# A change to a kernel

A Trainium2 kernel in raw Bass. Each change is traced through the code before it is run; then its result is given, and at the end why.

## The inputs

From the reference program:

~~~python
D_MODEL = 1024
BATCH = 1
SEQ = 512
DEPTH = 1
POOL_WINDOWS = (2, 4, 8, 16)
POOL_GROUPS = len(POOL_WINDOWS)
POOL_WIDTH = D_MODEL
POOL_GROUP = POOL_WIDTH // POOL_GROUPS
SGU_CHUNK = 128
SGU_WIDTH = D_MODEL
SGU_HEADS = 8
SGU_HEAD_DIM = SGU_WIDTH // SGU_HEADS
N_BRANCHES = 2
IN_WIDTH = POOL_WIDTH + 2 * SGU_WIDTH + N_BRANCHES * D_MODEL
D_FF = 2816
CONV_WIDTH = 3
PLE_DIM = 256
EPS = 1e-6
DEPTH_2 = 2
N_MIXERS = 2
A_HEADS = 16
A_KV_HEADS = 2
A_HEAD_DIM = 64
WINDOW = 128
BLOCK = 128
NUM_BUCKETS = 32
MAX_DISTANCE = 128
B_HEADS = 16
Q_LORA = 256
KV_LORA = 128
QK_NOPE = 64
QK_ROPE = 32
V_DIM = 64
ROPE_BASE = 10000.0
NEG = -1e30
N_A_LAYERS = (DEPTH_2 + 1) // 2
N_B_LAYERS = DEPTH_2 // 2
A_IN_COLS = (A_HEADS + 2 * A_KV_HEADS) * A_HEAD_DIM
B_IN_COLS = Q_LORA + KV_LORA + QK_ROPE
_drawn_inputs = setup_inputs
def setup_inputs(seed=0):
    out = dict(first_inputs(seed))
    for name, value in second_inputs(seed + 1).items():
        if name != "x":
            out[name + "_2"] = value
    return out
def setup_inputs(seed=0):
    import zlib
    import numpy as np
    out = dict(_drawn_inputs(seed))
    spreads = {}
    factors = {'sgu_norm': 8.0,
     'b_spatial': 3.188,
     'conv_b': 3.411,
     'ple_norm': 6.614,
     'a_q_gain_2': 6.822,
     'a_k_gain_2': 6.367,
     'a_sinks_2': 3.137,
     'b_q_norm_2': 8.0,
     'b_kv_norm_2': 5.158,
     'b_q_gain_2': 8.0,
     'b_k_gain_2': 7.998}
    for name, (base, spread) in spreads.items():
        noise = np.random.default_rng([zlib.crc32(name.encode()), seed]).standard_normal(out[name].shape)
        drawn = base * np.exp(spread * noise) if base else spread * noise
        out[name] = __import__('jax').numpy.asarray(drawn.astype(out[name].dtype))
    for name, factor in factors.items():
        out[name] = (out[name] * factor).astype(out[name].dtype)
    return out
~~~

## The kernel

This version passes the check below. Parts that the changes do not touch are left out, as marked.

~~~python
import math
from contextlib import ExitStack
import numpy as np
import concourse.bass as bass
from concourse import mybir
F32 = mybir.dt.float32
F32R = mybir.dt.float32r
BF16 = mybir.dt.bfloat16
I32 = mybir.dt.int32
ALU = mybir.AluOpType
ACT = mybir.ActivationFunctionType
AX = mybir.AxisListType
T, D, DFF = 512, 1024, 2816
EPS = 1e-6
# ... lines 15 to 26 left out
        self.events, self.vacant, self.latest, self.final = {}, {}, {}, False
    def at(self, name):
        if name in self.events:
            return self.events[name]
        assert not self.final, name
        return None, 0
# ... lines 33 to 40 left out
    def up(self, *names, free=None):
        self.n += self.step
        event = (self.sem, self.n)
        if not self.table.final:
            for name in names:
                assert name not in self.table.events, name
                self.table.events[name] = event
            for name in free if isinstance(free, list) else [free] if free else []:
                self.table.vacant.setdefault(name, []).append(event)
        self.table.latest[self.engine] = event
        return self.sem, self.step
# ... lines 52 to 54 left out
    def wait_ge(self, sem, value):
        if value and self.known.get(sem.name, 0) < value:
            self.known[sem.name] = value
            self.e.wait_ge(sem, value)
# ... lines 59 to 65 left out
        self.slots, self.home, self.before = list(slots), home, before
        self.holder, self.i = [None] * len(slots), -1
    def take(self, name):
        assert name not in self.home, name
        self.i = (self.i + 1) % len(self.slots)
        self.home[name], self.before[name] = self.slots[self.i], self.holder[self.i]
        self.holder[self.i] = name
        return name
    def part(self, k):
        other = Ring(self.slots[-k:], self.home, self.before)
        other.holder = self.holder[-k:]
        self.slots, self.holder, self.i = self.slots[:-k], self.holder[:-k], -1
        return other
# ... lines 79 to 90 left out
    def square(src, k, c0, w=256):
# ... lines 92 to 95 left out
        for h, (c0, n) in enumerate(THIRDS):
# ... lines 97 to 134 left out
        tiles.append(("bg", i, [(0, 2, 384, a["b_w_uq_2"][0][:, 384 * i:384 * i + 384]),
                                (768, 1, 512, a["b_w_ukv_2"][0][:, 512 * i:512 * i + 512])]))
# ... lines 137 to 142 left out
def order(tiles):
    steps, home, before = [], {}, {}
    banks, tmps = Ring(range(8), home, before), Ring(range(3), home, before)
# ... lines 146 to 149 left out
    def do(*step):
        steps.append(step)
# ... lines 152 to 159 left out
    def next_tile(name, i, ahead=2):
        n = now["use"]
        assert tiles[n][0:2] == (name, i), (tiles[n][0:2], name, i)
        now["use"] += 1
        while now["split"] <= min(n + ahead, NW - 1):
            split()
            load()
        return n
# ... lines 168 to 178 left out
    def dense(names, n, K, src, vi=0, base=0, kw=0, scaled=False, wide=False, ring=None):
        ready = hkeys() if src == "H" else pkeys()
# ... lines 181 to 191 left out
    def scale(names):
# ... lines 193 to 227 left out
    def norm_begin_twice(nver, R):
# ... lines 229 to 238 left out
        def third():
# ... lines 240 to 253 left out
        for h, (c0, n) in enumerate(THIRDS):
# ... lines 255 to 505 left out
def out_partial(name, src, bases, keys, ring, next_tile, norm_step, add_x, do, after=None, sums=None, late=8):
    units = [(j, c) for j in range(4) for c in range(8)]
    held = {}
    def run(n):
        for j, c in units[:n]:
            base = bases[j % len(bases)]
            if c == 0:
                held[j] = next_tile(name, j, 1)
            b = ring.take((name, j, c))
            do("dense", b, held[j], 0, 2, src, keys(), base, c)
            norm_step()
            add_x(c, b, 1.0)
            if j == 3:
                if after:
                    after(c)
                if c < late:
                    sums(c)
            if c == 7:
                do("used", held[j])
        del units[:n]
    return run
def attend_a_order(steps, banks, tmps, next_tile, norm_step, hkeys, pv, xv, h_new, h_pair, stats, add_x, do, dense):
# ... lines 528 to 547 left out
            do("used", tile[g])
# ... lines 549 to 569 left out
    def attended(c):
        q = 8 + c % 4
        pv[q] += 1
        do("pair", q, pv[q], "bank", ("a_o", c), ("a_v", 2 * c + 1), ("ao", (c - 4) // 2, 7) if c > 3 else None)
# ... lines 574 to 585 left out
    scored, turned, summed = banks.part(2), banks.part(2), banks.part(1)
    LT, LV, LO = 2, 3, 7
    out_units = out_partial("ao", "P", [8, 10], lambda: [("p", q, pv[q]) for q in range(16)], banks, next_tile,
                            norm_step, add_x, do, lambda c: h_pair(c, "ffn_norm2_2", 0), lambda c: stats(c, "s1"))
    for i in range(16 + LV):
# ... lines 591 to 609 left out
        if i >= LV:
            values(i - LV)
# ... lines 612 to 614 left out
        if i >= LV and (i - LV) % 2:
            attended((i - LV) // 2)
        if i >= LO:
            out_units(2)
        if i == 11:
            h_new("s1")
    for ring in (scored, turned, summed, products[0]):
        banks.join(ring)
    out_units(32)
def attend_b_order(banks, tmps, next_tile, norm_step, hkeys, h_new, h_pair, stats, add_x, do):
    do("b_begin")
    def latent(i, n):
        banks.take(("b_c", i))
        tmps.take(("t_bc", i))
        do("b_latent", i, n, hkeys())
        norm_step()
    n = next_tile("bkv", 0)
    latent(2, n)
    banks.take(("b_kr",))
# ... lines 634 to 657 stand in the diff
        if (u, g % 2) == (1, 1):
# ... lines 659 to 668 stand in the diff
        if c % 4 == 0:
            tile["out"] = next_tile("bo", (i, c // 4), 1)
        b = ("bo", i, c)
        banks.take(b)
        do("b_out", b, tile["out"], i, c)
        add_x(c, b, 1.0)
        if i:
            h_pair(c, "ffn_norm2_2", 8)
# ... lines 677 to 731 stand in the diff
    h_new("s3")
    for ring in (scored, turned, summed):
        banks.join(ring)
    tmps.join(third)
# ... lines 736 to 741 left out
def build(nc, a, out, ctx):
# ... lines 743 to 746 left out
    at, maybe = table.at, table.maybe
# ... lines 748 to 751 left out
    steps, home, before = order(tiles)
# ... lines 753 to 762 left out
    ident, ones = sb("ident", [128, 128]), sb("ones", [128, 128])
# ... lines 764 to 771 left out
    sm = sb("sm", [128, 320])
    ropt = sb("ropt", [128, 8, 64])
    smi = sb("smi", [128, 4], I32)
    nt = sb("nt", [128, 32])
# ... lines 776 to 778 left out
    gq_a, gk_a, gq_b, gk_b = sm[:, 5:6], sm[:, 6:7], sm[:, 7:8], sm[:, 8:9]
    lo = sm[:, 9:10]
    mhalf, most = sm[:, 11:12], sm[:, 12:13]
# ... lines 782 to 785 left out
    rs4 = sm[:, 132:136]
    kr2 = sm[:, 136:140]
    mneg, sums, small = sm[:, 160:192], sm[:, 192:224], sm[:, 224:320]
    BS = nc.dram_tensor("bias_scratch", (16, 4, 128, 256), F32, kind="Internal").ap()
    PS = nc.dram_tensor("pos_scratch", (T + 128,), I32, kind="Internal").ap()
    bank_full = signal("pe", "s_bank_full")
    w_hi, pair_hi, act_out = signal("act", "s_w_hi"), signal("act", "s_pair_hi"), signal("act", "s_act_out")
    w_lo, pair_lo, dve_out = signal("dve", "s_w_lo"), signal("dve", "s_pair_lo"), signal("dve", "s_dve_out")
    x_new = signal("dve", "s_x_new")
    w_lo_pool, pool_out = signal("pool", "s_w_lo_pool"), signal("pool", "s_pool_out")
    landed = {n: signal("dma", "d_" + n, 16) for n in (
        "x0", "x1", "par", "sm", "pos", "pos2", "rb", "ws", "p", "fill", "bw", "out", "bias0", "bias1", "raw0", "raw1")}
    def f(ap):
        return ap.bitcast(F32)
    def bank(name):
        return BANK[home[name]][:, :]
    def tmp(name):
        return TMP[:, home[name], 16:528]
# ... lines 804 to 844 left out
    SEG = [(0, 128), (128, 384), (384, 640), (640, 896)]
# ... lines 846 to 858 left out
    v_scale, v_shift, y_scale = pkf[:, 0:16], pkf[:, 16:32], pkf[:, 32:48]
    lat, lat2, rs4sq = pkf[:, 48:56], pkf[:, 56:64], pkf[:, 64:68]
    fac = [pkf[:, 112 + 16 * x:128 + 16 * x] for x in range(2)]
    ss, ny_v, ny_y = ([pkf[:, z + 16 * x:z + 16 + 16 * x] for x in range(2)] for z in (144, 208, 240))
    nmax = [pkf[:, 72 + 4 * x:76 + 4 * x] for x in range(2)]
    qts = [x.rearrange("p (n h d) -> p n h d", n=4, h=2) for x in (mflat(0, 3)[:, 0:768], mflat(0, 3)[:, 768:1536])]
    kts = [x.rearrange("p (n h d) -> p n h d", n=4, h=2) for x in (mflat(3, 6)[:, 0:768], mflat(3, 6)[:, 768:1536])]
    QK = [[(Hh[:, 4 + 2 * x + e, :], Hl[:, 4 + 2 * x + e, :]) for e in range(2)] for x in range(2)]
    PT = [[[pflat(W, 1536 + 1280 * y + z0, 1536 + 1280 * y + z1) for W in (Ph, Pl)]
# ... lines 868 to 877 left out
    sc_b = 96 ** -0.5
# ... lines 879 to 891 left out
    def pe_program(pe):
        mm, turn = pe.e.matmul, pe.e.transpose
# ... lines 894 to 897 left out
        def vacant(name):
            for event in vacated(name):
                pe.wait_ge(*event)
            return bank(name)
        def four(o, src, part=128):
            for n in range(4):
                last = turn(o[0:part, 128 * n:128 * n + 128], src(n), ident[:, :])
            return last
# ... lines 906 to 913 left out
        for kind, *s in steps:
# ... lines 915 to 945 left out
            elif kind == "dense_wide":
                names, n, vi, K, src, keys, base, c0 = s
# ... lines 948 to 1052 left out
            elif kind == "a_k_turn":
# ... lines 1054 to 1056 left out
                four(o, lambda n: kd[:, n, g, :, :].rearrange("p u d -> p (u d)")).then_inc(*bank_full.up(("a_kt", g)))
            elif kind == "a_q_turn":
# ... lines 1059 to 1061 left out
                four(o, lambda n: qt[:, n, 128 * hp:128 * hp + 128]).then_inc(*bank_full.up(("a_qt", g, hp)))
            elif kind == "a_scores":
# ... lines 1064 to 1069 left out
                for m in range(2):
# ... lines 1071 to 1075 left out
                    ins.then_inc(*bank_full.up(("a_s", h, m)))
            elif kind == "a_turns":
# ... lines 1078 to 1084 left out
                ins.then_inc(*bank_full.up(("a_t", h, m)))
            elif kind == "a_values":
# ... lines 1087 to 1098 left out
                ins.then_inc(*bank_full.up(("a_v", h)))
            elif kind == "b_latent":
# ... lines 1101 to 1104 left out
                cc = slice(0, 128) if i == 2 else slice(128 * i, 128 * i + 128)
# ... lines 1106 to 1108 left out
                ins.then_inc(*bank_full.up(("b_c", i)))
            elif kind == "b_kr":
                n, keys = s
                wh, wl = weights(n, 0)
                o = vacant(("b_kr",))
                for k in range(8):
                    pe.wait_ge(*at(keys[k]))
                    ins = mm3(o[0:32, :], wh[:, k, 128:160], wl[:, k, 128:160], Hh[:, k, :], Hl[:, k, :], k == 0, k == 7)
# ... lines 1117 to 1129 stand in the diff
                o = vacant(("b_krt",))
                pe.wait_ge(*at("b_kr_raw"))
                for n in range(4):
                    ins = turn(o[:, 32 * n:32 * n + 32], tmp(("t_kr",))[0:32, 128 * n:128 * n + 128], ident[0:32, 0:32])
                ins.then_inc(*bank_full.up(("b_krt",), free=("t_kr",)))
            elif kind == "b_unit":
# ... lines 1136 to 1140 left out
                    ins = project(o, weights(n, 0), 192 * x, 192, (2 * half, 2 * half + 1), 256, 2, (Ph, Pl),
                                  [("b_cT", 0), ("b_cT", 1)])
                else:
                    ins = project(o, weights(n, 1), 256 * x, 256, (2 * half, 2 * half + 1), 256, 1,
# ... lines 1145 to 1158 stand in the diff
                o = vacant(("b_s", h, part))
                pe.wait_ge(*at(("b_qT", h)))
                pe.wait_ge(*at(("b_kT", h)))
                for n, z in PARTS_B[part]:
                    L, qs = 128 * (n + 1), slice(128 * n, 128 * n + 128)
                    mm(o[:, z:z + L], ql[0:96, qs], kh[0:96, 0:L], start=True, stop=False)
                    mm(o[:, z:z + L], qh[0:96, qs], kl[0:96, 0:L], start=False, stop=False)
                    ins = mm(o[:, z:z + L], qh[0:96, qs], kh[0:96, 0:L], start=False, stop=True)
                ins.then_inc(*bank_full.up(("b_s", h, part)))
            elif kind == "b_turns":
                h, part = s
                E = EB[h % 3]
                o = vacant(("b_t", h, part))
                pe.wait_ge(*at(("b_scaled", h)))
                for i, (j, n) in enumerate(TURNED_B[part]):
                    ins = turn(o[:, 128 * i:128 * i + 128], E[n][:, 128 * j:128 * j + 128], ident[:, :])
                ins.then_inc(*bank_full.up(("b_t", h, part), free=[("t_e", 2), ("t_e", 3)] if (h, part) == (14, 2) else ()))
            elif kind == "b_values":
# ... lines 1177 to 1191 left out
                ins.then_inc(*bank_full.up(("b_v", h)))
            elif kind == "b_out":
# ... lines 1194 to 1202 left out
                ins.then_inc(*bank_full.up(b))
    def act_program(act):
        run = act.e.activation
        def vacant(name):
            for event in vacated(name):
                act.wait_ge(*event)
            return tmp(name)
# ... lines 1210 to 1212 left out
        for kind, *s in steps:
            if kind == "mark":
                table.alias((s[0], "act"), "act")
            elif kind == "split":
                n, _ = s
                for i, (x, y) in enumerate(halves(n)):
                    act.wait_ge(*at(("raw", n)))
                    if n > 2:
                        act.wait_ge(*at(("used", n - 3)))
# ... lines 1222 to 1289 left out
            elif kind == "v":
# ... lines 1291 to 1294 left out
                for q in range(2):
                    ins = run(vv[:, 256 * q:256 * q + 256], o[:, 256 * q:256 * q + 256], ACT.Gelu,
                              scale=rs4[:, 2 * half + q:2 * half + q + 1])
# ... lines 1298 to 1363 left out
            elif kind == "a_kv":
# ... lines 1365 to 1369 left out
                act.wait_ge(*at(("rs4", "a")))
# ... lines 1371 to 1376 left out
                ins.then_inc(*pair_hi.up(("a_v_hi", half)))
            elif kind == "a_q_out":
# ... lines 1379 to 1382 left out
                run(sq, o, ACT.Square, scale=rs4[:, b:b + 1]).then_inc(*act_out.up(("a_qsq", g, b)))
                if g:
                    act.wait_ge(*at(("a_qt", g - 1, 1)))
                run(qt[:, b, :], o, ACT.Copy, scale=rs4[:, b:b + 1]).then_inc(
                    *act_out.up(("a_q", g, b), free=("aq", g, b)))
            elif kind == "a_k_turn":
                g, = s
                act.wait_ge(*at(("a_kt", g)))
                run(Ph[:, g, :], bank(("a_kt", g)), ACT.Copy, scale=gk_a8).then_inc(*pair_hi.up(("a_kT_hi", g)))
            elif kind == "a_q_turn":
# ... lines 1393 to 1397 left out
                run(QT[c % 4][0], bank(("a_qt", g, hp)), ACT.Copy, scale=gq_a).then_inc(*pair_hi.up(("a_qT_hi", c)))
            elif kind == "a_exp":
# ... lines 1400 to 1405 left out
                run(es, nm, ACT.Exp, bias=sinkc[:, h:h + 1]).then_inc(*act_out.up(("a_exp", h)))
            elif kind == "a_pt":
# ... lines 1408 to 1412 left out
                run(Ph[:, q, 0:w], bank(("a_t", h, m))[:, 0:w], ACT.Copy).then_inc(*pair_hi.up(("a_pt_hi", h, m)))
            elif kind == "b_begin":
                all_gone(("norm", "b"))
            elif kind == "b_latent":
                i, _, _ = s
                g = gain("b_q_norm_2", i) if i < 2 else gain("b_kv_norm_2", 0)
                sq = vacant(("t_bc", i))
                act.wait_ge(*at(("b_c", i)))
                run(Ph[:, i, :], bank(("b_c", i)), ACT.Copy, scale=g).then_inc(*pair_hi.up(("b_cT_hi", i)))
                run(sq, bank(("b_c", i)), ACT.Square).then_inc(*act_out.up(("b_csq", i)))
            elif kind == "b_kr":
# ... lines 1424 to 1429 stand in the diff
                for n in range(4):
                    ins = run(kr[:, n, :], bank(("b_krt",))[:, 32 * n:32 * n + 32], ACT.Copy, scale=rs4[:, n:n + 1])
                ins.then_inc(*act_out.up("b_krn", free=("b_krt",)))
            elif kind == "b_unit":
                g, u, _ = s
                x, half = g % 2, u % 2
                tb = slice(2 * half, 2 * half + 2)
                o, t = bank(("b_u", g, u)), vacant(("t_bu", g, u))
                act.wait_ge(*at(("b_u", g, u)))
                if u < 2:
# ... lines 1440 to 1442 left out
                    if g > 1:
                        act.wait_ge(*at(("b_kt", 2 * g - 3)))
                    run(qts[x][:, tb, :, :].rearrange("p n h d -> p n (h d)"), src, ACT.Copy).then_inc(
                        *act_out.up(("b_uqk", g, u), free=("b_u", g, u)))
                else:
                    b4 = o.rearrange("p (n h d) -> p n h d", n=2, h=2)
                    run(t[:, 0:256].rearrange("p (m d) -> p m d", m=4), o.rearrange("p (m d) -> p m d", m=4)[:, :, 0:64],
                        ACT.Square).then_inc(*act_out.up(("b_usq", g, u)))
# ... lines 1451 to 1457 stand in the diff
                        n = 2 * half + q
                        dst = vB[g % 4][0][:, n, :].rearrange("p (h d) -> p h d", d=64)[:, 0:3:2, :]
# ... lines 1460 to 1473 stand in the diff
                if h > 3:
                    act.wait_ge(*at(("b_rsum", h - 4)))
                for part in (1, 2) if late else (0,):
                    act.wait_ge(*at(("b_max", h, part)))
                    for n, z in PARTS_B[part]:
                        ins = run(E[n], E[n], ACT.Exp, bias=nmax[h % 2][:, n:n + 1], scale=-1.0,
                                  accum_out=sums[:, y + n:y + n + 1])
                    ins.then_inc(*act_out.up(("b_exp", h, part)))
            elif kind == "b_pt_hi":
                h, part = s
                w = 128 * len(TURNED_B[part])
                act.wait_ge(*at(("b_t", h, part)))
                if h > 1:
                    act.wait_ge(*at(("b_v", h - 2)))
                run(PT[h % 2][part][0], bank(("b_t", h, part))[:, 0:w], ACT.Copy).then_inc(
                    *pair_hi.up(("b_pT_hi", h, part)))
            elif kind == "b_attended":
                c, = s
                act.wait_ge(*at(("b_v", 2 * c + 1)))
                run(OB[c][0], bank(("b_o", c)), ACT.Copy).then_inc(*pair_hi.up(("hb_hi", c)))
    def dve_program(dve):
        tt, ts, stt, copy, reduce = (dve.e.tensor_tensor, dve.e.tensor_scalar, dve.e.scalar_tensor_tensor,
                                     dve.e.tensor_copy, dve.e.tensor_reduce)
        rsqrts = []
        def vacant(name):
            for event in vacated(name):
                dve.wait_ge(*event)
            return tmp(name)
# ... lines 1502 to 1504 left out
        def rsqrt(dst, src, n, name, free=None):
# ... lines 1506 to 1509 left out
            ts(v, src, 1.0 / n, EPS, ALU.mult, ALU.add).then_inc(*dve_out.up((name, "mean"), free=free))
            root(dst, name)
        def root(dst, name):
            w = dst.shape[1]
            v, u = nt[:, 0:w], nt[:, 16:16 + w]
            dve.wait_ge(*at((name, "mean")))
            ts(u.bitcast(I32), v.bitcast(I32), 1, None, ALU.logical_shift_right).then_inc(*dve_out.up((name, "half")))
            dve.wait_ge(*at((name, "half")))
            ts(dst.bitcast(I32), u.bitcast(I32), -1.0, float(0x5F3759DF), ALU.mult, ALU.add).then_inc(
                *dve_out.up((name, 0)))
            for i in range(3):
                dve.wait_ge(*at((name, i)))
                tt(u, dst, dst, ALU.mult).then_inc(*dve_out.up((name, i, "y2")))
                dve.wait_ge(*at((name, i, "y2")))
                stt(u, u, -0.5, v, ALU.mult, ALU.mult).then_inc(*dve_out.up((name, i, "vy2")))
                dve.wait_ge(*at((name, i, "vy2")))
                stt(dst, u, 1.5, dst, ALU.add, ALU.mult).then_inc(*dve_out.up(name if i == 2 else (name, i + 1)))
# ... lines 1527 to 1531 left out
        def low_of(name, q, ver, src, hi, free):
            dve.wait_ge(*at(hi))
            tt(Pl[:, q, :], src, f(Ph[:, q, :]), ALU.subtract).then_inc(*pair_lo.up(("p", q, ver), free=free))
        for kind, *s in steps:
# ... lines 1536 to 1771 left out
            elif kind == "trig":
                TWO_PI = 2 * math.pi
                c1 = float(np.float32(6.28125))
# ... lines 1775 to 1854 left out
            elif kind == "a_q_norm":
# ... lines 1856 to 1861 left out
                tt(qv, qv, rq.unsqueeze(2).broadcast_to([128, 16, 64]), ALU.mult).then_inc(*dve_out.up(("a_qn", g)))
            elif kind == "a_k_turn":
                g, = s
                dve.wait_ge(*at(("a_kT_hi", g)))
                stt(Pl[:, g, :], bank(("a_kt", g)), gk_a8, f(Ph[:, g, :]), ALU.mult, ALU.subtract).then_inc(
                    *pair_lo.up(("a_kT", g), free=("a_kt", g)))
            elif kind == "a_q_turn":
# ... lines 1869 to 1872 left out
                stt(ql, bank(("a_qt", g, hp)), gq_a, f(qh), ALU.mult, ALU.subtract).then_inc(
                    *pair_lo.up(("a_qT", c), free=("a_qt", g, hp)))
            elif kind == "a_soft":
# ... lines 1876 to 1878 left out
                for m in range(2):
# ... lines 1880 to 1884 left out
                    for n in (2 * m, 2 * m + 1):
                        z0, z1 = SEG[n]
                        c0 = SEG[2 * m][0]
# ... lines 1888 to 1891 left out
                ts(nm, mx, -1.0, None, ALU.mult).then_inc(*dve_out.up(("a_nmax", h)))
            elif kind == "a_norm":
# ... lines 1894 to 1897 left out
                tt(sums_, sums_, es, ALU.add).then_inc(*dve_out.up(("a_sum", h)))
                dve.wait_ge(*at(("a_sum", h)))
                dve.e.reciprocal(sums_, sums_).then_inc(*dve_out.up(("a_rsum", h)))
            elif kind == "a_pt":
# ... lines 1902 to 1904 left out
                tt(Pl[:, q, 0:w], bank(("a_t", h, m))[:, 0:w], f(Ph[:, q, 0:w]), ALU.subtract).then_inc(
                    *pair_lo.up(("p", q, ver), free=("a_t", h, m)))
            elif kind == "b_begin":
                all_gone(("norm", "b"))
            elif kind == "b_latent":
# ... lines 1910 to 1913 left out
                stt(Pl[:, i, :], bank(("b_c", i)), g, f(Ph[:, i, :]), ALU.mult, ALU.subtract).then_inc(
                    *pair_lo.up(("b_cT", i), free=("b_c", i)))
            elif kind == "b_kr_turn":
                dve.wait_ge(*at("b_krn"))
                dve.wait_ge(*at("rotations"))
                tt(kr_t0, kr, kr, ALU.mult).then_inc(*dve_out.up("b_krsq"))
# ... lines 1920 to 1925 stand in the diff
                tt(kr_t1[:, :, 16:32], kr[:, :, 0:16], s_[:, :, 16:32], ALU.mult).then_inc(*dve_out.up("b_kr_products"))
# ... lines 1927 to 1958 stand in the diff
                at0 = 8 * (u // 2) + 4 * half
                src = tmp(("t_bu", g, u))[:, 0:384 if u < 2 else 256].rearrange("p (m d) -> p m d", m=4)
                dve.wait_ge(*at(("b_usq", g, u)))
                if g > 1:
                    dve.wait_ge(*at(("b_F", g - 2)))
                reduce(ss[g % 2][:, at0:at0 + 4], src, AX.X, ALU.add).then_inc(
                    *dve_out.up(("b_uss", g, u), free=("t_bu", g, u)))
                if u > 1:
                    b4 = bank(("b_u", g, u)).rearrange("p (n h d) -> p n h d", n=2, h=2)
                    dve.wait_ge(*at(("b_v_hi", g, u)))
                    for q in range(2):
                        n = 2 * half + q
                        hi, lo_ = (W[:, n, :].rearrange("p (h d) -> p h d", d=64)[:, 0:3:2, :] for W in vB[g % 4])
# ... lines 1972 to 1983 stand in the diff
                dve.wait_ge(*at(("b_F", h // 2)))
                dve.wait_ge(*at(("b_s", h, part)))
                if h > 1:
                    dve.wait_ge(*at(("b_exp", h - 2, 2)))
                if h > 2:
                    dve.wait_ge(*at(("b_t", h - 3, 2)))
                if h == 2:
                    for n in (3, 2):
                        for event in vacated(("t_e", n)):
                            dve.wait_ge(*event)
                for n, z in PARTS_B[part]:
                    L, i = 128 * (n + 1), 2 * n + h % 2
                    ins = dve.e.tensor_tensor_reduce(E[n], bank(("b_s", h, part))[:, z:z + L], maskb[:, 512 - L:512],
                                                     F[:, i:i + 1], most, ALU.add, ALU.min, nm[:, n:n + 1])
                ins.then_inc(*dve_out.up(("b_max", h, part), free=("b_s", h, part)))
            elif kind == "b_pt_lo":
                h, part = s
                w = 128 * len(TURNED_B[part])
                hi, lo_ = PT[h % 2][part]
                dve.wait_ge(*at(("b_pT_hi", h, part)))
                tt(lo_, bank(("b_t", h, part))[:, 0:w], f(hi), ALU.subtract).then_inc(
                    *pair_lo.up(("b_pT", h, part), free=("b_t", h, part)))
            elif kind == "b_sum":
                h, = s
                y = 4 * (h % 4)
                dve.wait_ge(*at(("b_exp", h, 2)))
                dve.e.reciprocal(sums[:, y:y + 4], sums[:, y:y + 4]).then_inc(*dve_out.up(("b_rsum", h)))
            elif kind == "b_attended":
                c, = s
                dve.wait_ge(*at(("hb_hi", c)))
                tt(OB[c][1], bank(("b_o", c)), f(OB[c][0]), ALU.subtract).then_inc(
                    *pair_lo.up(("hb", c), free=("b_o", c)))
    def pool_program(pool):
        memset, select, tt = pool.e.memset, pool.e.affine_select, pool.e.tensor_tensor
        for kind, *s in steps:
            if kind == "mark":
                table.alias((s[0], "pool"), "pool")
            elif kind == "consts":
                memset(ident[:, :], 0.0).then_inc(*pool_out.up("ident0"))
# ... lines 2023 to 2031 left out
                memset(maskb[:, :], 0.0).then_inc(*pool_out.up("maskb0"))
# ... lines 2033 to 2038 left out
                memset(TMP[:, :, 0:16], 0.0).then_inc(*pool_out.up("const"))
            elif kind == "split":
                n, low = s
                if low == "pool":
                    for i, (x, y) in enumerate(halves(n)):
                        pool.wait_ge(*at(("w_hi", n, i)))
                        pool.wait_ge(*at(("used", n - 3)))
                        tt(Wl[:, n % 3, x:y], RAW[:, n % 2, x:y], f(Wh[:, n % 3, x:y]), ALU.subtract).then_inc(
                            *w_lo_pool.up(*([("w_lo", n)] if i else [])))
            elif kind == "stats":
                nv, c, _ = s
                if c:
                    pool.wait_ge(*at(("sq_in", nv, c)))
                    pool.wait_ge(*at(("sq", nv, c - 1)))
                    tt(SQ, SQ, tmp(("t_sq", nv, c)), ALU.add).then_inc(
                        *pool_out.up(("sq", nv, c), free=("t_sq", nv, c)))
            elif kind == "stats2":
                c, _ = s
                if c:
                    pool.wait_ge(*at(("sq2_in", c)))
                    pool.wait_ge(*at(("sq2", c - 1)))
                    tt(SQ2, SQ2, tmp(("t_sq2", c)), ALU.add).then_inc(*pool_out.up(("sq2", c), free=("t_sq2", c)))
            elif kind == "v_norm":
                pool.wait_ge(*at("ws_landed"))
                select(out=wsp, in_=wsp, compare_op=ALU.is_ge, fill=0.0, base=0, pattern=[[0, 8], [-1, 128]],
                       channel_multiplier=1).then_inc(*pool_out.up("ws_masked"))
            elif kind == "bias_consts":
# ... lines 2066 to 2070 left out
                ins.then_inc(*pool_out.up("bounds"))
                memset(rb2[:, 16:32], 0.0).then_inc(*pool_out.up("rb_zero"))
            elif kind == "a_begin":
# ... lines 2074 to 2078 left out
                ins.then_inc(*pool_out.up("a_pad"))
            elif kind == "a_norm":
# ... lines 2081 to 2086 left out
                tt(v, v, rs[:, 1:4].unsqueeze(2).broadcast_to([128, 3, 256]), ALU.mult).then_inc(
                    *pool_out.up(("a_scaled", h)))
            elif kind == "b_begin":
# ... lines 2090 to 2094 left out
                ins.then_inc(*pool_out.up("b_pad"))
            elif kind == "b_rotate":
                g, = s
                q = qts[g % 2]
                t0 = pki[:, 128:384].bitcast(F32).rearrange("p (n h d) -> p n h d", n=4, h=2)
                t1, t2 = (x.rearrange("p (n h d) -> p n h d", n=4, h=2) for x in (krt[:, :], M[:, 7, 384:512]))
                c_, s_ = (table_of(0, i).unsqueeze(2).broadcast_to([128, 4, 2, 32]) for i in range(2))
                pool.wait_ge(*at("b_krot"))
                if g:
                    pool.wait_ge(*at(("b_rot", g - 1)))
# ... lines 2105 to 2107 left out
                tt(t1, q[:, :, :, 80:96], s_[:, :, :, 0:16], ALU.mult)
                tt(t2, q[:, :, :, 64:80], s_[:, :, :, 16:32], ALU.mult).then_inc(
                    *pool_out.up(("b_rot_products", g)))
                pool.wait_ge(*at(("b_rot_products", g)))
# ... lines 2112 to 2137 stand in the diff
                tt(kts[x][:, :, :, 64:96], krot.unsqueeze(2).broadcast_to([128, 4, 2, 32]),
                   rk_.unsqueeze(3).broadcast_to([128, 4, 2, 32]), ALU.mult)
                kf = kts[x].rearrange("p n h d -> p (n h) d")
                pool.wait_ge(*at(("b_uqk", g, 3)))
                tt(kf[:, :, 0:64], kf[:, :, 0:64], fk.unsqueeze(2).broadcast_to([128, 8, 64]), ALU.mult).then_inc(
                    *pool_out.up(("b_ks", g)))
            elif kind == "b_sum":
# ... lines 2145 to 2147 left out
                for n in range(4):
                    ins = tt(E[n], E[n], sums[:, y + n:y + n + 1].broadcast_to([128, 128 * (n + 1)]), ALU.mult)
                ins.then_inc(*pool_out.up(("b_scaled", h)))
    def out_m(i):
        return M[:, 2 * i:2 * i + 2, :].rearrange("p a b -> p (a b)").rearrange("p (n d) -> p n d", n=4)
    def sp_program(sp):
        dma = sp.e.dma_start
        pos = flat(a["positions_2"])
        for kind, *s in steps:
# ... lines 2157 to 2179 left out
            elif kind == "small_loads":
# ... lines 2181 to 2185 left out
                dma(smi[:, :], pos.rearrange("(n p) -> p n", p=128)).then_inc(*landed["sm"].up())
                dma(sinkc, a["a_sinks_2"].broadcast_to([128, 16])).then_inc(*landed["sm"].up())
                for name, d in (("a_q_gain_2", gq_a), ("a_k_gain_2", gk_a)):
                    gcol = flat(a[name]).rearrange("(n o) -> n o", o=1)
                    dma(d[0:64, :], gcol).then_inc(*landed["sm"].up())
                    dma(d[64:128, :], gcol).then_inc(*landed["sm"].up())
                for i, (name, d, row) in enumerate((("b_q_gain_2", gq_b, grow_q), ("b_k_gain_2", gk_b, grow_k))):
                    dma(d[0:64, :], flat(a[name]).rearrange("(n o) -> n o", o=1)[0:64, :]).then_inc(*landed["sm"].up())
                    dma(row, a[name][:, 64:96].broadcast_to([128, 32])).then_inc(
# ... lines 2195 to 2279 left out
~~~

## The check

Each version is built for the chip and then run in the instruction-level simulator with its race detector on. The run must end, and the outputs must be finite and agree with the reference within bounds. A version can fail by a data race, a semaphore race, a deadlock, NaN or inf, wrong values, a read of memory that it has not written, or a refusal by the build. The simulator fills memory that was never written with NaN and refuses most reads of bytes that still belong to an earlier tile. The race detector takes semaphore waits and drains, with what follows from them, as order. Queue order serves between TensorE's matmuls and transposes, except in the row-tile case below; on another engine it does not order a compute instruction's write after an earlier compute instruction's read, whatever the distance. It also counts as data races, when nothing orders them, two engines on one PSUM bank and 32-partition quadrant, reads included; two matmuls from different row tiles of one tiling mode into one bank and quadrant; and two Pool instructions in which different Q7 cores both read or both write the same 16 partitions, the cores being counted from each operand's start partition. A wait on an engine's compute instruction covers its earlier compute instructions. Most reads of SBUF or PSUM bytes last written under another tensor's name are refused, padding included.

## Change 1, to the kernel above

~~~diff
--- before.py
+++ after.py
@@ -634,24 +634,17 @@
     tmps.take(("t_kr",))
     do("b_kr", n, hkeys())
     do("used", n)
-    banks.take(("b_ss",))
+    banks.take(("b_ss", 1))
     do("b_sumsq", 1)
+    do("b_factors", 1)
     n = next_tile("bq", 0)
     latent(0, n)
     banks.take(("b_krt",))
     do("b_kr_turn")
-    latent(1, n)
-    do("used", n)
-    do("b_sumsq", 0)
-    do("b_factors")
-    third = tmps.part(2)
-    for n in (3, 2):
-        third.take(("t_e", n))
-    scored, turned, summed = banks.part(3), banks.part(2), banks.part(1)
     tile = {}
     def unit(g, u):
         if (u, g % 2) == (2, 0):
-            tile[g // 2] = next_tile("bg", g // 2, 1)
+            tile[g // 2] = next_tile("bg", g // 2, 1 if g else 0)
         banks.take(("b_u", g, u))
         tmps.take(("t_bu", g, u))
         do("b_unit", g, u, tile[g // 2])
@@ -659,10 +652,9 @@
             do("used", tile[g // 2])
     def rotate(g):
         do("b_rotate", g)
-    def head_qk(h):
-        for name in ("b_qt", "b_kt"):
-            banks.take((name, h))
-        do("b_qk", h)
+    def head_qk(h, e):
+        banks.take((("b_qt", "b_kt")[e], h))
+        do("b_qk", h, e)
     def attended(c):
         do("b_attended", c)
     def out_unit(i, c):
@@ -677,55 +669,76 @@
             stats(c, "s3")
         if c % 4 == 3:
             do("used", tile["out"])
-    for g in range(2):
-        for u in (2, 3, 0, 1):
-            unit(g, u)
-        rotate(g)
-        do("b_norm", g)
-        do("b_scale", g)
-    head_qk(0)
+    for u in (2, 3):
+        unit(0, u)
+    do("b_norm", 0, 8, 16)
+    do("b_scale", 0)
+    latent(1, n)
+    do("used", n)
+    for u in (2, 3):
+        unit(1, u)
+    do("b_norm", 1, 8, 16)
+    banks.take(("b_ss", 0))
+    do("b_sumsq", 0)
+    do("b_factors", 0)
+    for u in (0, 1):
+        unit(0, u)
+    rotate(0)
+    do("b_norm", 0, 0, 8)
+    head_qk(0, 1)
+    for u in (0, 1):
+        unit(1, u)
+    head_qk(0, 0)
+    do("b_scale", 1)
+    rotate(1)
+    do("b_norm", 1, 0, 8)
+    third = tmps.part(2)
+    for n in (3, 2):
+        third.take(("t_e", n))
+    scored, turned, summed = banks.part(3), banks.part(2), banks.part(1)
     LT, LV, LO = 2, 3, 11
     for i in range(16 + LV):
-        t = i - LT
+        t, v = i - LT, i - LV
         if 0 <= t < 16:
             for part in range(2):
                 turned.take(("b_t", t, part))
                 do("b_turns", t, part)
             do("b_pt_hi", t, 0)
             do("b_pt_hi", t, 1)
-        if i < 16:
-            for part in range(3):
-                scored.take(("b_s", i, part))
-                do("b_scores", i, part)
-            do("b_exp", i, 0)
-            if i < 15:
-                head_qk(i + 1)
-        if i >= LV:
-            v = i - LV
+            do("b_pt_lo", t, 0)
+        for part in range(3) if i < 16 else ():
+            scored.take(("b_s", i, part))
+            do("b_scores", i, part)
+            if part == 0:
+                do("b_exp", i, 0)
+                if 0 <= t:
+                    do("b_pt_lo", t, 1)
+        if t in (14, 15):
+            do("b_pt_lo", t, 1)
+        if i < 15:
+            for e in range(2):
+                head_qk(i + 1, e)
+        if 0 <= t < 16:
+            turned.take(("b_t", t, 2))
+            do("b_turns", t, 2)
+            do("b_pt_hi", t, 2)
+            do("b_pt_lo", t, 2)
+        if v >= 0:
             if v % 2 == 0:
                 summed.take(("b_o", v // 2))
             do("b_values", v)
         if i < 16:
             do("b_exp", i, 1)
-        if 0 <= t < 16:
-            do("b_pt_lo", t, 0)
-            do("b_pt_lo", t, 1)
-        if i < 16:
             do("b_sum", i)
         if i < 12:
             g = i // 2 + 2
             for u in (0, 1) if i % 2 else (2, 3):
                 unit(g, u)
-        if 0 <= t < 16:
-            turned.take(("b_t", t, 2))
-            do("b_turns", t, 2)
-            do("b_pt_hi", t, 2)
-            do("b_pt_lo", t, 2)
-        if i >= LV and (i - LV) % 2:
-            attended((i - LV) // 2)
+        if v >= 0 and v % 2:
+            attended(v // 2)
         if i < 12 and i % 2:
             rotate(g)
-            do("b_norm", g)
+            do("b_norm", g, 0, 16)
             do("b_scale", g)
         if i >= LO:
             out_unit(0, i - LO)
@@ -1117,13 +1130,13 @@
                 ins.then_inc(*bank_full.up(("b_kr",)))
             elif kind == "b_sumsq":
                 e, = s
-                o = vacant(("b_ss",))
+                o = vacant(("b_ss", e))
                 rows = (2,) if e else (0, 1)
                 for i in rows:
                     pe.wait_ge(*at(("b_csq", i)))
                 for n in range(4):
                     for i in rows:
-                        ins = mm(o[:, 4 * e + n:4 * e + n + 1], tmp(("t_bc", i))[:, 128 * n:128 * n + 128], ones[:, 0:1],
+                        ins = mm(o[:, n:n + 1], tmp(("t_bc", i))[:, 128 * n:128 * n + 128], ones[:, 0:1],
                                  start=i == rows[0], stop=i == rows[-1])
                 ins.then_inc(*bank_full.up(("b_sumsq", e), free=[("t_bc", i) for i in rows]))
             elif kind == "b_kr_turn":
@@ -1145,14 +1158,12 @@
                                   (Ph[:, 2:3, :], Pl[:, 2:3, :]), [("b_cT", 2)])
                 ins.then_inc(*bank_full.up(("b_u", g, u)))
             elif kind == "b_qk":
-                h, = s
+                h, e = s
                 x, hl = (h // 2) % 2, h % 2
-                pe.wait_ge(*at(("b_rot", h // 2)))
-                o = vacant(("b_qt", h))
-                four(o, lambda n: qts[x][:, n, hl, :], 96).then_inc(*bank_full.up(("b_qt", h)))
-                pe.wait_ge(*at(("b_ks", h // 2)))
-                o = vacant(("b_kt", h))
-                four(o, lambda n: kts[x][:, n, hl, :], 96).then_inc(*bank_full.up(("b_kt", h)))
+                src, ready, name = ((qts, "b_rot", "b_qt"), (kts, "b_ks", "b_kt"))[e]
+                pe.wait_ge(*at((ready, h // 2)))
+                o = vacant((name, h))
+                four(o, lambda n: src[x][:, n, hl, :], 96).then_inc(*bank_full.up((name, h)))
             elif kind == "b_scores":
                 h, part = s
                 (qh, ql), (kh, kl) = QK[h % 2]
@@ -1424,6 +1435,7 @@
                 t = vacant(("t_kr",))
                 act.wait_ge(*at(("b_kr",)))
                 run(t[0:32, :], bank(("b_kr",))[0:32, :], ACT.Copy).then_inc(*act_out.up("b_kr_raw", free=("b_kr",)))
+                run(sm[:, 13:14], mhalf, ACT.Exp)
             elif kind == "b_kr_turn":
                 act.wait_ge(*at(("b_krt",)))
                 act.wait_ge(*at(("rs4", "b")))
@@ -1451,7 +1463,7 @@
                     if g > 1:
                         act.wait_ge(*at(("b_kt", 2 * g - 3)))
                     run(kts[x][:, tb, :, 0:64], b4[:, :, :, 0:64], ACT.Copy).then_inc(*act_out.up(("b_uqk", g, u)))
-                    act.wait_ge(*at("b_lat"))
+                    act.wait_ge(*at(("b_lat", 1)))
                     if g > 3:
                         act.wait_ge(*at(("b_v", 2 * g - 7)))
                     for q in range(2):
@@ -1460,14 +1472,14 @@
                         ins = run(dst, b4[:, q, :, 64:128], ACT.Copy, scale=lat[:, 4 + n:5 + n])
                     ins.then_inc(*pair_hi.up(("b_v_hi", g, u)))
             elif kind == "b_qk":
-                h, = s
-                for e, (name, g) in enumerate((("b_qt", gq_b), ("b_kt", gk_b))):
-                    act.wait_ge(*at((name, h)))
-                    act.wait_ge(*at("small"))
-                    if h > 1:
-                        act.wait_ge(*at(("b_s", h - 2, 2)))
-                    run(QK[h % 2][e][0][0:96, :], bank((name, h))[0:96, :], ACT.Copy, scale=g[0:96, :]).then_inc(
-                        *pair_hi.up((name + "_hi", h)))
+                h, e = s
+                name, g = (("b_qt", gq_b), ("b_kt", gk_b))[e]
+                act.wait_ge(*at((name, h)))
+                act.wait_ge(*at("small"))
+                if h > 1:
+                    act.wait_ge(*at(("b_s", h - 2, 2)))
+                run(QK[h % 2][e][0][0:96, :], bank((name, h))[0:96, :], ACT.Copy, scale=g[0:96, :]).then_inc(
+                    *pair_hi.up((name + "_hi", h)))
             elif kind == "b_exp":
                 h, late = s
                 y, E = 4 * (h % 4), EB[h % 3]
@@ -1920,6 +1932,8 @@
                 dve.wait_ge(*at("b_krsq"))
                 reduce(kr2, kr_t0, AX.X, ALU.add).then_inc(*dve_out.up("b_kr2"))
                 dve.wait_ge(*at("b_kr2"))
+                ts(v_shift[:, 8:16].rearrange("p (n h) -> p n h", h=2), kr2.unsqueeze(2).broadcast_to([128, 4, 2]), 1.0 / 96,
+                   EPS, ALU.mult, ALU.add).then_inc(*dve_out.up("b_shift_k"))
                 c_, s_ = table_of(1, 0), table_of(1, 1)
                 tt(kr_t0, kr, c_, ALU.mult)
                 tt(kr_t1[:, :, 0:16], kr[:, :, 16:32], s_[:, :, 0:16], ALU.mult)
@@ -1927,32 +1941,32 @@
                 dve.wait_ge(*at("b_kr_products"))
                 tt(krot, kr_t0, kr_t1, ALU.add).then_inc(*dve_out.up("b_krot"))
             elif kind == "b_factors":
-                o = bank(("b_ss",))[:, 0:8].rearrange("p (e n) -> p e n", e=2)
+                e, = s
+                cols, both = slice(4 * e, 4 * e + 4), slice(8 * e, 8 * e + 8)
                 def twice(x):
                     return x.unsqueeze(2).broadcast_to([128, x.shape[1], 2])
                 def pairs(x):
                     return x.rearrange("p (n h) -> p n h", h=2)
-                tt(rs4sq, rs4, rs4, ALU.mult).then_inc(*dve_out.up("b_rs4sq"))
-                dve.wait_ge(*at("b_rs4sq"))
-                dve.wait_ge(*at(("b_sumsq", 1)))
-                dve.wait_ge(*at(("b_sumsq", 0)))
-                tt(lat2.rearrange("p (e n) -> p e n", e=2), o, rs4sq.unsqueeze(1).broadcast_to([128, 2, 4]),
-                   ALU.mult).then_inc(*dve_out.up("b_lat_ss", free=("b_ss",)))
-                dve.wait_ge(*at("b_lat_ss"))
-                ts(nt[:, 0:4], lat2[:, 0:4], 1.0 / 256, EPS, ALU.mult, ALU.add)
-                ts(nt[:, 4:8], lat2[:, 4:8], 1.0 / 128, EPS, ALU.mult, ALU.add).then_inc(*dve_out.up(("b_lat_r", "mean")))
-                root(lat, "b_lat_r")
-                dve.wait_ge(*at("b_lat_r"))
-                tt(lat.rearrange("p (e n) -> p e n", e=2), lat.rearrange("p (e n) -> p e n", e=2),
-                   rs4.unsqueeze(1).broadcast_to([128, 2, 4]), ALU.mult).then_inc(*dve_out.up("b_lat"))
-                dve.wait_ge(*at("b_lat"))
-                tt(lat2, lat, lat, ALU.mult).then_inc(*dve_out.up("b_lat2"))
-                dve.wait_ge(*at("b_lat2"))
-                ts(pairs(v_scale), twice(lat2), 1.0 / 96, None, ALU.mult)
-                dve.e.memset(v_shift[:, 0:8], EPS)
-                ts(pairs(v_shift[:, 8:16]), twice(kr2), 1.0 / 96, EPS, ALU.mult, ALU.add)
-                ts(pairs(y_scale[:, 0:8]), twice(lat[:, 0:4]), -sc_b, None, ALU.mult)
-                copy(pairs(y_scale[:, 8:16]), twice(lat[:, 4:8])).then_inc(*dve_out.up("b_factors"))
+                if e:
+                    tt(rs4sq, rs4, rs4, ALU.mult).then_inc(*dve_out.up("b_rs4sq"))
+                    dve.wait_ge(*at("b_rs4sq"))
+                else:
+                    dve.e.memset(v_shift[:, 0:8], EPS)
+                dve.wait_ge(*at(("b_sumsq", e)))
+                tt(lat2[:, cols], bank(("b_ss", e))[:, 0:4], rs4sq, ALU.mult).then_inc(
+                    *dve_out.up(("b_lat_ss", e), free=("b_ss", e)))
+                dve.wait_ge(*at(("b_lat_ss", e)))
+                ts(nt[:, 0:4], lat2[:, cols], 1.0 / (128 if e else 256), EPS, ALU.mult, ALU.add).then_inc(
+                    *dve_out.up((("b_lat_r", e), "mean")))
+                root(lat[:, cols], ("b_lat_r", e))
+                dve.wait_ge(*at(("b_lat_r", e)))
+                tt(lat[:, cols], lat[:, cols], rs4, ALU.mult).then_inc(*dve_out.up(("b_lat", e)))
+                dve.wait_ge(*at(("b_lat", e)))
+                tt(lat2[:, cols], lat[:, cols], lat[:, cols], ALU.mult).then_inc(*dve_out.up(("b_lat2", e)))
+                dve.wait_ge(*at(("b_lat2", e)))
+                ts(pairs(v_scale[:, both]), twice(lat2[:, cols]), 1.0 / 96, None, ALU.mult)
+                ts(pairs(y_scale[:, both]), twice(lat[:, cols]), 1.0 if e else -sc_b, None, ALU.mult).then_inc(
+                    *dve_out.up(("b_factors", e)))
             elif kind == "b_unit":
                 g, u, _ = s
                 half = u % 2
@@ -1972,12 +1986,12 @@
                         ins = stt(lo_, b4[:, q, :, 64:128], lat[:, 4 + n:5 + n], f(hi), ALU.mult, ALU.subtract)
                     ins.then_inc(*pair_lo.up(("b_v_lo", g, u), free=("b_u", g, u)))
             elif kind == "b_qk":
-                h, = s
-                for e, (name, done, g) in enumerate((("b_qt", "b_qT", gq_b), ("b_kt", "b_kT", gk_b))):
-                    hi, lo_ = QK[h % 2][e]
-                    dve.wait_ge(*at((name + "_hi", h)))
-                    stt(lo_[0:96, :], bank((name, h))[0:96, :], g[0:96, :], f(hi[0:96, :]), ALU.mult, ALU.subtract).then_inc(
-                        *pair_lo.up((done, h), free=(name, h)))
+                h, e = s
+                name, done, g = (("b_qt", "b_qT", gq_b), ("b_kt", "b_kT", gk_b))[e]
+                hi, lo_ = QK[h % 2][e]
+                dve.wait_ge(*at((name + "_hi", h)))
+                stt(lo_[0:96, :], bank((name, h))[0:96, :], g[0:96, :], f(hi[0:96, :]), ALU.mult, ALU.subtract).then_inc(
+                    *pair_lo.up((done, h), free=(name, h)))
             elif kind == "b_scores":
                 h, part = s
                 F, nm, E = fac[(h // 2) % 2], nmax[h % 2], EB[h % 3]
@@ -2112,26 +2126,32 @@
                 tt(q[:, :, :, 64:80], t0[:, :, :, 0:16], t1, ALU.add)
                 tt(q[:, :, :, 80:96], t0[:, :, :, 16:32], t2, ALU.add).then_inc(*pool_out.up(("b_rot", g)))
             elif kind == "b_norm":
-                g, = s
-                x = g % 2
-                pool.wait_ge(*at("b_factors"))
-                pool.wait_ge(*at(("b_uss", g, 1)))
+                g, c0, c1 = s
+                v, y = ny_v[g % 2][:, c0:c1], ny_y[g % 2][:, c0:c1]
+                if c1 == 16:
+                    pool.wait_ge(*at(("b_factors", 1)))
+                    pool.wait_ge(*at("b_shift_k"))
+                    pool.wait_ge(*at(("b_uss", g, 3)))
+                if c0 == 0:
+                    pool.wait_ge(*at(("b_factors", 0)))
+                    pool.wait_ge(*at(("b_uss", g, 1)))
                 if g > 1:
                     pool.wait_ge(*at(("b_max", 2 * g - 3, 2)))
                     pool.wait_ge(*at(("b_ks", g - 2)))
-                tt(ny_v[x], ss[x], v_scale, ALU.mult).then_inc(*pool_out.up(("b_y", g, "scaled")))
-                pool.wait_ge(*at(("b_y", g, "scaled")))
-                tt(ny_v[x], ny_v[x], v_shift, ALU.add).then_inc(*pool_out.up(("b_y", g, "mean")))
-                pool.wait_ge(*at(("b_y", g, "mean")))
-                tt(ny_y[x], ny_v[x], mhalf.broadcast_to([128, 16]), ALU.pow).then_inc(*pool_out.up(("b_y", g)))
-                pool.wait_ge(*at(("b_y", g)))
-                tt(fac[x], ny_y[x], y_scale, ALU.mult).then_inc(*pool_out.up(("b_F", g)))
+                tt(v, ss[g % 2][:, c0:c1], v_scale[:, c0:c1], ALU.mult).then_inc(*pool_out.up(("b_y", g, c0, "scaled")))
+                pool.wait_ge(*at(("b_y", g, c0, "scaled")))
+                tt(v, v, v_shift[:, c0:c1], ALU.add).then_inc(*pool_out.up(("b_y", g, c0, "mean")))
+                pool.wait_ge(*at(("b_y", g, c0, "mean")))
+                tt(y, v, mhalf.broadcast_to([128, c1 - c0]), ALU.pow).then_inc(*pool_out.up(("b_y", g, c0)))
+                pool.wait_ge(*at(("b_y", g, c0)))
+                tt(fac[g % 2][:, c0:c1], y, y_scale[:, c0:c1], ALU.mult).then_inc(
+                    *pool_out.up(*([("b_Fk", g)] if c1 == 16 else []), *([("b_F", g)] if c0 == 0 else [])))
             elif kind == "b_scale":
                 g, = s
                 x = g % 2
                 rk_ = ny_y[x][:, 8:16].rearrange("p (n h) -> p n h", n=4)
                 fk = fac[x][:, 8:16]
-                pool.wait_ge(*at(("b_F", g)))
+                pool.wait_ge(*at(("b_Fk", g)))
                 pool.wait_ge(*at("b_krot"))
                 if g > 1:
                     pool.wait_ge(*at(("b_kt", 2 * g - 3)))
~~~

### Trace

1. Hunks in the diff's order.
 - Order, start: `("b_ss",)` becomes `("b_ss", 1)` and `("b_ss", 0)`. `b_factors` is split by e. `latent(1, n)` and `b_sumsq 0` move later, and `third` and the bank parts move below the prologue.
 - `unit`: the ahead of `next_tile("bg", ...)` is 0 for g = 0. `head_qk` takes e.
 - Prologue: units (0,2), (0,3), then `latent(1, n)`, then units (1,2), (1,3), `b_sumsq 0` and the rest. The loop reorders `b_pt_lo`, `b_turns` part 2 and `head_qk`.
 - PE: `b_sumsq` writes columns 0:4 of its own bank, and `b_qk` does one transpose group per step.
 - ACT: a spare `Exp` into `sm[:, 13:14]`, the wait on `("b_lat", 1)`, and `b_qk` by e.
 - DVE: `v_shift[:, 8:16]` is written in `b_kr_turn`, `b_factors` by e, `b_qk` by e.
 - Pool: `b_norm` by column range, with the new event `b_Fk`. `b_scale` waits on `b_Fk`.

2. Weight slots. `next_tile("bq", 0)` has ahead 2, so with bkv = n0 and bq = n0+1 it splits through n0+3. Slot n0 % 3 needs `used(n0)`, which `do("used", n)` issues beforehand. The bg tile n0+2 is therefore already split when `unit(0, 2)` asks for it with ahead 0. The outer `n` is still bq at `latent(1, n)`, because `for n in (3, 2)` now stands below it. No conflict over weights.

3. Banks. `("b_ss", 1)` is freed by `free=("b_ss", e)` in `b_factors 1`, and `("b_ss", 0)` likewise. `b_sumsq` e = 1 writes with rows (2,), each column with start and stop true. For e = 0 rows 0 and 1 accumulate column by column, and each column closes before the next one opens. The factors read `bank(("b_ss", e))[:, 0:4]`, matching the written columns.

4. Tmps ring. `tmps` is `Ring(range(3), home, before)`, and `take` advances `self.i` modulo 3 and records the slot's previous holder. Call the slot of `t_bc 2` slot 0. First count only the printed takes:
 - `("t_bc", 2)` slot 0
 - `("t_kr",)` slot 1
 - `("t_bc", 0)` slot 2
 - `("t_bu", 0, 2)` slot 0, before = `t_bc 2`
 - `("t_bu", 0, 3)` slot 1, before = `t_kr`
 - `("t_bc", 1)` slot 2, before = `t_bc 0`

 Slot 0 is freed by `b_sumsq 1`, which rows (2,) release. Slot 1 is freed by `b_krt` with `free=("t_kr",)`. Both are issued earlier on PE, so those two takes are safe.

5. Question: what frees `t_bc 0`? Only `ins.then_inc(*bank_full.up(("b_sumsq", e), free=[("t_bc", i) for i in rows]))` with e = 0 and rows (0, 1). That PE step first runs `pe.wait_ge(*at(("b_csq", i)))` for i = 0 and i = 1. `b_csq 1` is incremented by ACT's `run(sq, bank(("b_c", i)), ACT.Square)` in `b_latent` 1. Before that, ACT runs `sq = vacant(("t_bc", i))`, which waits on every event of `vacated(name)`, here the release of `t_bc 0`, that is `b_sumsq 0`.
 - ACT at `b_latent` 1 waits for PE's `b_sumsq 0`.
 - PE at `b_sumsq 0` waits for ACT's `b_csq 1`.

 ACT's wait stands in its own stream before the Square, and no other engine writes `b_csq 1`. This is a cycle.

6. Does a hidden take change the count? `norm_step()` inside `latent(0, n)` may take tmps, and its body is left out. After `t_bc 0` there are at least three printed takes before `b_sumsq 0`: `t_bu 0 2`, `t_bu 0 3` and `t_bc 1`. On a three-slot ring any third take after `t_bc 0` lands on its slot, so extra takes only move the blocked instruction earlier. With one extra take, `t_bu 0 3` inherits it, and ACT's `vacant(("t_bu", g, u))` in `b_unit` waits for `b_sumsq 0` ahead of `b_latent` 1 in the same stream. If the extra taker were written by another engine, that wait would sit elsewhere; with none seen, the printed order stands. The ring would need more than three slots to escape, and the only printed widening of `tmps` is `tmps.join(third)`, which returns its own two slots after this block.

7. Old order for comparison: `t_bc 2`, `t_kr`, `t_bc 0`, `t_bc 1` used slots 0, 1, 2, 0, and `b_sumsq 0` followed directly before any unit. There `t_bc 1` inherited `t_bc 2`, long released. Both inputs of `b_sumsq 0` had to be live together, and the change puts two more takes between them.

8. PE progress at the stall: `b_unit 0 2`, `b_unit 0 3` and `b_latent 1` need banks and weights, not tmps, so PE can reach them. It can get no further than `b_sumsq 0`. DVE's `b_factors 0` and Pool's `("b_factors", 0)` wait then starve behind it.

9. `b_factors 1` and `rs4`. It opens with `tt(rs4sq, rs4, rs4, ALU.mult)` and no wait. Formerly DVE had first waited on `b_krn`, which ACT produces after its wait on `("rs4", "b")`. Now it precedes `b_kr_turn`. The Trainium skill's Vector engine page says the DRAIN does not make a same-engine read-after-write safe. The lines that produce `rs4` for "b" and the DVE waits around them are left out, so a data race here is possible and stays open.

10. Other places. `nt` in `b_factors` is written after a wait on `("b_lat_ss", e)`, a DVE event later than earlier users of `nt`. `b_norm` with c1 = 16 waits `b_shift_k` before using `v_shift[:, 8:16]`. With c0 = 0 it waits `("b_factors", 0)`, whose final increment follows the memset of `v_shift[:, 0:8]`. The wait on `("b_F", h // 2)` in `b_scores` follows the second call for g 0 and 1, and the first call's columns 8:16 are earlier on Pool. The spare `Exp` writes one column of `sm`; lines that might name column 13 are left out. The dropped `b_F` wait in `b_scale` is replaced by `b_Fk`, whose instruction wrote `fac[:, 8:16]`.

11. Weighing. The cycle between ACT's `vacant(("t_bc", 1))` and PE's `b_sumsq 0` rests on printed lines and holds on every schedule, since both waits are in fixed streams. The `rs4` read is a possible race resting on unseen lines. The forecast is that the kernel will hang in the prologue of the second attention layer.

Verdict before the run: it deadlocks (chance of passing: 4 in 100).

### Result

The version failed with a data race.

~~~text
RaceCondition: Single-core race (core 0)
READ(sm) without proper synchronization with prior op WRITE(sm) which is DVE instruction #1799, but this READ is only synchronized with DVE instructions through #1798.
Prior Instruction I-20911 : DVE TensorScalarPtr wait:S[s_dve_out]>=875 out=[dt.float32@sm_set+132:[[320, 128], [1, 4]]] in=[dt.float32@nt_set+16:[[32, 128], [1, 4]], 1.5, dt.float32@sm_set+132:[[320, 128], [1, 4]]] op0=AluOpType.add reverse0=False op1=AluOpType.mult reverse1=False apply_transpose=False is_tensor_scalar_addr=False is_scalar_tensor_tensor=True is_tensor_tensor_scan=False negate_second_output=False  update:S[s_dve_out]++1
Current Instruction I-20912 : DVE TensorTensor out=[dt.float32@pkf_set+64:[[384, 128], [1, 4]]] in=[dt.float32@sm_set+132:[[320, 128], [1, 4]], dt.float32@sm_set+132:[[320, 128], [1, 4]]] op=AluOpType.mult  update:S[s_dve_out]++1
~~~

## Trying a fix

Step 9 found it: I-20912 is the unwaited `rs4sq` product, reading `sm_set+132`, which I-20911 (DVE #1799) writes; the read is ordered only through #1798. It needs a wait on `("rs4", "b")`. The race stopped the run before the cycle of step 5, which is mended too.

~~~diff
--- before.py
+++ after.py
@@ -642,4 +642,8 @@
     banks.take(("b_krt",))
     do("b_kr_turn")
+    latent(1, n)
+    do("used", n)
+    banks.take(("b_ss", 0))
+    do("b_sumsq", 0)
     tile = {}
     def unit(g, u):
@@ -674,11 +678,7 @@
     do("b_norm", 0, 8, 16)
     do("b_scale", 0)
-    latent(1, n)
-    do("used", n)
     for u in (2, 3):
         unit(1, u)
     do("b_norm", 1, 8, 16)
-    banks.take(("b_ss", 0))
-    do("b_sumsq", 0)
     do("b_factors", 0)
     for u in (0, 1):
@@ -1949,4 +1949,5 @@
                     return x.rearrange("p (n h) -> p n h", h=2)
                 if e:
+                    dve.wait_ge(*at(("rs4", "b")))
                     tt(rs4sq, rs4, rs4, ALU.mult).then_inc(*dve_out.up("b_rs4sq"))
                     dve.wait_ge(*at("b_rs4sq"))
~~~

The wait covers the last write of `rs4`. With `latent(1, n)` and `b_sumsq 0` ahead of the units, `t_bc 1` inherits the released `t_bc 2`, and `t_bu 0 3` inherits `t_bc 0` after its release. Take counts are unchanged, and `b_factors 0` frees its bank before the ring returns to it. The split factors, early key units and new loop order stay. The spare `Exp` into column 13 and left-out storage aliases remain the main risk. Chance of passing: 77 in 100.

The patched version passed the check.

The run confirms the wait and the move together; neither was run alone, so the cycle is not proven by a run, and the patched version was not run on a chip. The wait cures the race. The move gives up the delay of `latent(1, n)` behind the first two key units and of `b_sumsq 0` behind the first four. By the printed takes, `b_sumsq 0` could likely have stayed behind `unit(1, 3)`, with `latent(1, n)` alone moved; not run.

## Why change 1 failed

The deciding rule comes from the Trainium skill's VectorE page: queue order does not make a same-engine read-after-write safe. Before the change, completion of `rs4` reached DVE through ACT, whose `b_kr_turn` step waits on it. A wait on the completion increment is therefore a cure. By that page's measurements on trn2 (stale tails and stale statistics between consecutive DVE ops), a chip would likely read stale `rs4` too; not run.

The trace in hindsight. Step 9 quoted the guilty `tt` and named the lost `b_krn` wait, then left the race open. `root` prints the last write with its completion increment, ACT's wait prints the event name `("rs4", "b")`, and no printed DVE wait stands between them and the square.

Step 11 then ranked the hang first without comparing when each is met. ACT's branch for units 2 and 3 waits on `("b_lat", 1)`, which `b_factors` 1 produces after the racing read. In the printed order ACT therefore reaches `vacant(("t_bc", 1))` only after that read, so the race comes first.

The cycle of step 5 is still sound on the printed takes, and is likely a second fault that the first run never reached. The patched version lacks it, since `latent(1, n)` and `b_sumsq 0` stand ahead of the units. Step 8 omitted units (1, 2) and (1, 3), which PE meets before `b_sumsq 0` in the failing version.

To carry over. When a Vector step is moved ahead of another, list the waits it had inherited from that step, including those reached through another engine, and check each operand's last Vector writer for a completion wait. With two faults found, follow the waits to see which is met first.
